# A change to a kernel

A Trainium2 kernel in Tile. Each change is traced through the code before it is run; then its result is given, and at the end why.

## The inputs

From the reference program:

~~~python
D_MODEL = 2048
BATCH = 1
SEQ = 256
DEPTH = 2
N_META = 16
EPS = 1e-6
NEG = -1e30
ATT_BLOCK = 128
SWA_HEADS = 16
SWA_KV_HEADS = 4
SWA_HEAD_DIM = 64
SWA_WINDOW = 128
MLA_HEADS = 16
MLA_Q_RANK = 512
MLA_KV_RANK = 256
MLA_NOPE_DIM = 64
MLA_ROPE_DIM = 32
MLA_V_DIM = 64
ROPE_THETA = 10000.0
REC_EXPAND = 128
REC_HEADS = D_MODEL // REC_EXPAND
REC_VDIM = D_MODEL // REC_HEADS
REC_CHUNK = 64
D_FF = 5632
CONV_WIDTH = 3
N_ATT_LAYERS = (DEPTH + 1) // 2
N_REC_LAYERS = DEPTH // 2
SWA_Q = SWA_HEADS * SWA_HEAD_DIM
SWA_KV = SWA_KV_HEADS * SWA_HEAD_DIM
ATT_IN = SWA_Q + 2 * SWA_KV + MLA_Q_RANK + MLA_KV_RANK + MLA_ROPE_DIM
ATT_OUT = SWA_Q + MLA_HEADS * MLA_V_DIM
REC_K = REC_HEADS * REC_EXPAND
REC_V = REC_HEADS * REC_VDIM
REC_IN = 2 * REC_K + 2 * REC_V
kernel_name = 'hybrid_swa_mla_hgrn2_convffn_meta'
_drawn_inputs = setup_inputs
def setup_inputs(seed: int = 0) -> dict:
    key = jax.random.key(seed)
    ks = jax.random.split(key, 24)
    f32 = jnp.float32
    def w(k, shape, fan_in):
        return jax.random.normal(k, shape, f32) * (fan_in ** -0.5)
    def gain(k, shape):
        return 1.0 + 0.02 * jax.random.normal(k, shape, f32)
    NA, NR = N_ATT_LAYERS, N_REC_LAYERS
    return {
        'x': jax.random.normal(ks[0], (BATCH, SEQ, D_MODEL), f32),
        'meta_tokens': jax.random.normal(ks[1], (N_META, D_MODEL), f32),
        'mix_norm': gain(ks[2], (DEPTH, D_MODEL)),
        'ffn_norm': gain(ks[3], (DEPTH, D_MODEL)),
        'final_norm': gain(ks[4], (D_MODEL,)),
        'att_w_in': w(ks[5], (NA, D_MODEL, ATT_IN), D_MODEL),
        'att_sinks': 0.5 * jax.random.normal(ks[6], (NA, SWA_HEADS), f32),
        'mla_q_norm': gain(ks[7], (NA, MLA_Q_RANK)),
        'mla_w_uq': w(ks[8], (NA, MLA_Q_RANK, MLA_HEADS * (MLA_NOPE_DIM + MLA_ROPE_DIM)), MLA_Q_RANK),
        'mla_kv_norm': gain(ks[9], (NA, MLA_KV_RANK)),
        'mla_w_ukv': w(ks[10], (NA, MLA_KV_RANK, MLA_HEADS * (MLA_NOPE_DIM + MLA_V_DIM)), MLA_KV_RANK),
        'att_w_out': w(ks[11], (NA, ATT_OUT, D_MODEL), ATT_OUT),
        'rec_w_in': w(ks[12], (NR, D_MODEL, REC_IN), D_MODEL),
        'rec_lower_bounds': jax.random.normal(ks[13], (NR, REC_K), f32),
        'rec_out_norm': gain(ks[14], (NR, REC_VDIM)),
        'rec_w_out': w(ks[15], (NR, REC_V, D_MODEL), REC_V),
        'ffn_w_up': w(ks[16], (DEPTH, D_MODEL, D_FF), D_MODEL),
        'ffn_w_gate': w(ks[17], (DEPTH, D_MODEL, D_FF), D_MODEL),
        'ffn_conv_w': w(ks[18], (DEPTH, CONV_WIDTH, D_FF), CONV_WIDTH),
        'ffn_conv_b': 0.01 * jax.random.normal(ks[19], (DEPTH, D_FF), f32),
        'ffn_w_down': w(ks[20], (DEPTH, D_FF, D_MODEL), D_FF),
    }
def setup_inputs(seed=0):
    import zlib
    import numpy as np
    out = dict(_drawn_inputs(seed))
    spreads = {}
    factors = {'mix_norm': 3.524,
     'final_norm': 8.204,
     'att_sinks': 64.0,
     'mla_q_norm': 8.0,
     'mla_kv_norm': 8.0,
     'rec_out_norm': 18.172,
     'ffn_conv_b': 39.971,
     'ffn_norm': 8.0}
    for name, (base, spread) in spreads.items():
        noise = np.random.default_rng([zlib.crc32(name.encode()), seed]).standard_normal(out[name].shape)
        drawn = base * np.exp(spread * noise) if base else spread * noise
        out[name] = jnp.asarray(drawn.astype(out[name].dtype))
    for name, factor in factors.items():
        out[name] = (out[name] * factor).astype(out[name].dtype)
    return out
~~~

## The kernel

This version passes the check below. Parts that the changes do not touch are left out, as marked.

~~~python
from contextlib import ExitStack
from itertools import chain
import concourse.bass as bass
import concourse.tile as tile
from concourse import mybir
from concourse._compat import with_exitstack
F = mybir.dt.float32
R = mybir.dt.float32r
U8 = mybir.dt.uint8
AF = mybir.ActivationFunctionType
OP = mybir.AluOpType
PSUM = bass.MemoryType.PSUM
P = 128
D = 2048
NK = D // P
NM = 16
T = 272
# ... lines 18 to 20 left out
KP = 4
CW = 256
@with_exitstack
def trunk_kernel(ctx, tc, x, meta_tokens, mix_norm, ffn_norm, final_norm, att_w_in, att_sinks,
# ... lines 25 to 27 left out
    V, S, G, PE = nc.vector, nc.scalar, nc.gpsimd, nc.tensor
    const = ctx.enter_context(tc.tile_pool(name="const", bufs=1))
    raws = ctx.enter_context(tc.tile_pool(name="raws", bufs=3))
    his = ctx.enter_context(tc.tile_pool(name="his", bufs=4))
    los = ctx.enter_context(tc.tile_pool(name="los", bufs=4))
    nrm = ctx.enter_context(tc.tile_pool(name="nrm", bufs=1))
    psm = ctx.enter_context(tc.tile_pool(name="psm", bufs=4, space=PSUM))
    psa = ctx.enter_context(tc.tile_pool(name="psa", bufs=1, space=PSUM))
    def exp_ln_tables(after=None):
# ... lines 37 to 41 left out
    ctx.enter_context(tc.manual_schedule(engines={mybir.EngineType.PE}))
    ident = const.tile([P, P], F, name="ident")
    G.memset(ident, 0.0)
    G.affine_select(ident, ident, pattern=[[-1, P]], compare_op=OP.not_equal, fill=1.0, base=0,
                    channel_multiplier=1)
    ones = const.tile([P, P], F, name="ones")
    G.memset(ones, 1.0)
    epsc = const.tile([P, 1], F, name="epsc")
    G.memset(epsc, EPS)
    hs = const.tile([P, NK, T], F, name="hs")
    xs = const.tile([P, NK, 2, T], R, name="xs")
    xh, xl = xs[:, :, 0, :], xs[:, :, 1, :]
    gains = const.tile([P, 71], F, name="gains")
    MIX, QN, KVN, RON, FFN = 0, 32, 36, 38, 39
    convs = const.tile([P, 2, 4, 44], F, name="convs")
    later = []
    def load_vectors(pool, rows, n, at_once=False):
        base = rows[0][1]
        g_n = pool.tile([n, P], F, name=f"g_n{base}")
        for src, r, k in rows:
            later.append(lambda src=src, r=r, k=k: nc.sync.dma_start(g_n[r - base:r - base + k, :], src))
            if at_once:
                later.pop()()
        def turn():
            pg = psm.tile([P, n], F, name="mm")
            PE.transpose(pg, g_n, ident[:n, :n])
            V.tensor_copy(gains[:, base:base + n], pg)
        return turn
    def load_convs(pool):
        c_n = pool.tile([88, 2, 2, P], F, name="c_n")
        later.extend([
            lambda: nc.sync.dma_start(c_n[:, :, 0], ffn_conv_w[:, 0:2].rearrange("l w (k p) -> (w k) l p", p=P)),
            lambda: nc.sync.dma_start(c_n[:44, :, 1], ffn_conv_w[:, 2].rearrange("l (k p) -> k l p", p=P)),
            lambda: nc.sync.dma_start(c_n[44:, :, 1], ffn_conv_b.rearrange("l (k p) -> k l p", p=P))])
        def turn():
            pc = psm.tile([P, 4, 88], F, name="mm")
            for i in range(4):
                PE.transpose(pc[:, i], c_n[:, i // 2, i % 2], ident[:88, :88])
            V.tensor_copy(convs.rearrange("p l w k -> p (l w k)"), pc.rearrange("p i k -> p (i k)"))
        return turn
    def spread(steps):
        for _ in steps:
            if later:
                later.pop(0)()
            yield
    turns_of = [0, 0]
    def fetch(w, k0, nk, c0, ncols=CW):
        raw = raws.tile([P, nk, ncols], F, name="raw")
        nc.sync.dma_start(raw, w[k0 * P:(k0 + nk) * P, c0:c0 + ncols].rearrange("(k p) c -> p k c", p=P))
        return raw
    def split(raw):
        hi = his.tile(list(raw.shape), R, name="hi")
        lo = los.tile(list(raw.shape), R, name="lo")
        S.copy(hi, raw)
        V.tensor_sub(lo, raw, hi.bitcast(F))
        return hi, lo
    def piece(w, k0, nk, c0, ncols=CW):
        return split(fetch(w, k0, nk, c0, ncols))
    def mm3(ps, wh, wl, mh, ml, start, stop):
# ... lines 101 to 111 stand in the diff
                    hi, lo = ws[o // per]
                    cs = slice((o % per) * P, (o % per + 1) * P)
                    mm3(p[:, :n], hi[:, k, cs], lo[:, k, cs], mh, ml, a + k == 0, a + k == nk - 1)
                yield
    def banks(n=2):
        return [psm.tile([P, T], F, name="mm") for _ in range(n)]
    def project(w, c0, k0, nk, mov, n):
        ps = banks()
        for _ in stream(ps, w, c0, k0, nk, mov, n):
            pass
        return ps
    def weave(main, filler):
        for n in main:
            for _ in range(n):
                next(filler, None)
    def drain(gen):
        for _ in gen:
            pass
    def movx(t0):
        return lambda k: (xh[:, k, t0:T], xl[:, k, t0:T])
    acc = nrm.tile([P, T], F, name="acc")
    def prep_hi(i, gcol, t0=0):
        S.activation(xh[:, i, t0:], hs[:, i, t0:], AF.Copy, scale=gains[:, gcol + i:gcol + i + 1])
    def prep_lo(i, gcol, t0=0):
        g = gains[:, gcol + i:gcol + i + 1]
        V.scalar_tensor_tensor(xl[:, i, t0:], hs[:, i, t0:], g, xh[:, i, t0:].bitcast(F), op0=OP.mult,
                               op1=OP.subtract)
    def prep(i, gcol, t0=0, adder=V):
        prep_hi(i, gcol, t0)
        prep_lo(i, gcol, t0)
        squares(hs[:, i, t0:], i == 0, t0, None, adder)
    def squares(src, first, t0=0, a=None, adder=V):
        a = acc if a is None else a
        n = src.shape[-1]
        if first:
            S.activation(a[:, t0:t0 + n], src, AF.Square)
            return
        sq = nrm.tile([P, T], F, name="sq", bufs=2)
        S.activation(sq[:, :n], src, AF.Square)
        adder.tensor_add(a[:, t0:t0 + n], a[:, t0:t0 + n], sq[:, :n])
    def rstd_of(dim, t0=0, a=None, name="rstd"):
        a = acc if a is None else a
        n = T - t0
        ps = psa.tile([P, T], F, name="s", bufs=2)
        PE.matmul(ps[:, :n], ones, a[:, t0:], start=True, stop=True)
        v = nrm.tile([P, T], F, name="nv")
        V.tensor_scalar(v[:, :n], ps[:, :n], 1.0 / dim, EPS, op0=OP.mult, op1=OP.add)
        y = nrm.tile([P, T], F, name=name)
        S.activation(y[:, t0:], v[:, :n], AF.Ln)
        S.activation(y[:, t0:], y[:, t0:], AF.Exp, scale=-0.5)
        w = nrm.tile([P, T], F, name="nw")
        V.tensor_mul(w[:, :n], y[:, t0:], y[:, t0:])
        V.tensor_mul(w[:, :n], w[:, :n], v[:, :n])
# ... lines 165 to 231 stand in the diff
            G.memset(m_swa, 0.0)
            for c in (0, 2):
                G.affine_select(m_swa[:, c], m_swa[:, c], pattern=[[-1, P]], compare_op=OP.is_ge, fill=NEG,
                                base=0, channel_multiplier=1)
            G.affine_select(m_swa[:, 1], m_swa[:, 1], pattern=[[1, P]], compare_op=OP.is_gt, fill=NEG,
                            base=0, channel_multiplier=-1)
            m_q2 = at.tile([P, 2, P], F, name="m_q2")
            G.memset(m_q2, 0.0)
            G.affine_select(m_q2[:, 1], m_q2[:, 1], pattern=[[-1, P]], compare_op=OP.is_ge, fill=NEG,
                            base=0, channel_multiplier=1)
            m_m3 = at.tile([P, T], F, name="m_m3")
            m_s3 = at.tile([P, 144], F, name="m_s3")
            def last_masks():
                keys, rel, tok = [at.tile([P, 384], F, name="sc", bufs=3) for _ in range(3)]
                G.iota(tok[:, :P].rearrange("p (a b) -> p a b", b=32), pattern=[[0, 4], [1, 32]], base=240,
                       channel_multiplier=0, allow_small_or_imprecise_dtypes=True)
                tokc = at.tile([P, 2], F, name="mx", bufs=4)[:, 0:1]
                V.scalar_tensor_tensor(tok[:, P:2 * P], ident, 1.0, tok[:, :P], op0=OP.mult, op1=OP.mult,
                                       accum_out=tokc)
                G.iota(keys[:, :T], pattern=[[1, T]], base=0, channel_multiplier=0,
                       allow_small_or_imprecise_dtypes=True)
                V.tensor_scalar(rel[:, :T], keys[:, :T], tokc, None, op0=OP.subtract)
                V.tensor_scalar(m_m3, rel[:, :T], 0.0, NEG, op0=OP.is_gt, op1=OP.mult)
                V.tensor_scalar(m_s3, rel[:, P:T], -127.0, NEG, op0=OP.is_lt, op1=OP.mult)
                V.tensor_add(m_s3, m_s3, m_m3[:, P:])
            sink = at.tile([P, 16], F, name="sink")
            nsink = at.tile([P, 16], F, name="nsink")
            sink3 = at.tile([P, 4], F, name="sink3")
            nsink3 = at.tile([P, 4], F, name="nsink3")
            oh = at.tile([P, 8, T], R, name="oh")
            ol = at.tile([P, 8, T], R, name="ol")
            qh = at.tile([P, 4, T], R, name="qh")
            ql = at.tile([P, 4, T], R, name="ql")
            ckv = at.tile([P, 2, T], F, name="ckv")
            kvh = at.tile([P, 2, 384], R, name="kvh")
            kvl = at.tile([P, 2, 384], R, name="kvl")
            cs = at.tile([P, 2, T], F, name="cs")
            swap = [(i + 16) % 32 for i in range(32)]
            kr = at.tile([P, 2, T], F, name="kr")
            qacc = at.tile([P, T], F, name="qacc")
# ... lines 272 to 277 stand in the diff
                    sc = at.tile([P, 384], F, name="sc", bufs=3)
                mx = at.tile([P, 2], F, name="mx", bufs=4)
                parts = [(0, n1), (n1, n)] if n2 else [(0, n1)]
                c = len(parts)
                for q, (a, b) in enumerate(parts):
                    m = mask[q] if isinstance(mask, tuple) else mask[:, a:b]
                    V.tensor_tensor_reduce(sc[:, a:b], ps[:, a:b], m, scale=1.0, scalar=-3e38,
                                           op0=OP.add, op1=OP.max, accum_out=mx[:, q:q + 1])
                nm = at.tile([P, 2], F, name="nm", bufs=4)
                if nsnk is not None:
                    V.tensor_scalar(nm[:, :c], mx[:, :c], -scale, nsnk, op0=OP.mult, op1=OP.min)
                else:
                    V.tensor_scalar(nm[:, :c], mx[:, :c], -scale, None, op0=OP.mult)
                sm = at.tile([P, 2], F, name="sm", bufs=4)
                for q, (a, b) in enumerate(parts):
                    S.activation(sc[:, a:b], sc[:, a:b], AF.Exp, scale=scale, bias=nm[:, q:q + 1],
                                 accum_out=sm[:, q:q + 1])
                if snk is not None:
                    es = at.tile([P, 2], F, name="es", bufs=4)
                    S.activation(es[:, :c], nm[:, :c], AF.Exp, bias=snk)
                    V.tensor_add(sm[:, :c], sm[:, :c], es[:, :c])
                ri = at.tile([P, 2], F, name="ri", bufs=4)
                V.reciprocal(ri[:, :c], sm[:, :c])
                for q, (a, b) in enumerate(parts):
                    V.tensor_scalar(sc[:, a:b], sc[:, a:b], ri[:, q:q + 1], None, op0=OP.mult)
                return sc
            def out_split(ps, h_ap, l_ap):
                S.copy(h_ap, ps)
                V.tensor_sub(l_ap, ps, h_ap.bitcast(F))
            def halves_out(po, h0, val, pieces):
                for c, (a, b, prob) in enumerate(pieces):
                    for pp in range(2):
                        PE.matmul(po[64 * pp:64 * pp + 64, a:b], val(c, h0 + pp), prob(h0 + pp), start=(c == 0),
                                  stop=(c == len(pieces) - 1), skip_group_check=True)
            def out_part(k0, nk, xs, g):
                ps = banks()
                yield from stream(ps, w_out, g * CW, k0, nk, xs, T)
                for o in range(2):
                    V.tensor_add(hs[:, 2 * g + o, :], hs[:, 2 * g + o, :], ps[o])
            halves = [out_part(0, 8, lambda k: (oh[:, k, :], ol[:, k, :]), g) for g in range(8)]
            quarters = [out_part(8, 4, lambda k: (xh[:, 8 + k, :], xl[:, 8 + k, :]), g) for g in range(8)]
            with tc.tile_pool(name="swa", bufs=1, reuse_waits="tile") as sw:
                ks = sw.tile([P, 2, 4, T], R, name="ks")
                vz = sw.tile([P, 3, 4, 64], F, name="vz")
                p3 = [sw.tile([P, 256], F, name=f"p3_{i}") for i in range(2)]
                for i in range(2):
                    G.memset(p3[i], 0.0)
# ... lines 325 to 345 stand in the diff
                scale = 64.0 ** -0.5
                qas = {}
                cqs = []
# ... lines 349 to 377 stand in the diff
                        yield
                def swa(j):
                    qa = qas[j]
                    pt_s = at.tile([P, 4, 416], F, name="pt_s", bufs=2)
                    p3t = sw.tile([P, 4, 16], F, name="p3t", bufs=2)
                    es = {}
                    def product(ps, q, j, a, b):
                        PE.matmul(ps, q, ks[:, 0, j, a:b], start=True, stop=False)
                        PE.matmul(ps, q, ks[:, 1, j, a:b], start=False, stop=True)
                    def scores(i):
                        h = 4 * j + i
                        ss = psa.tile([P, 384], F, name="s", bufs=2)
                        product(ss[:, :P], qa[:, i, :P], j, 0, P)
                        product(ss[:, P:], qa[:, i, P:256], j, 0, 256)
                        es[i] = softmax(ss, P, 256, m_swa.rearrange("p a b -> p (a b)"), scale,
                                        sink[:, h:h + 1], nsink[:, h:h + 1])
                    yield 3 if j else 6
                    s3 = psa.tile([P, 144], F, name="s", bufs=2)
                    product(s3, lasts[j].rearrange("p h t -> p (h t)"), j, P, T)
                    e3 = softmax(s3, 144, 0, m_s3, scale, sink3[:, j:j + 1], nsink3[:, j:j + 1], p3[j % 2])
                    scores(0)
                    yield 4
                    for i in range(4):
                        if i < 3:
                            scores(i + 1)
                            yield 2
                        if i == 0:
                            t3 = psa.tile([P, 2, P], F, name="t", bufs=2)
                            for k in range(2):
                                PE.transpose(t3[:, k, :], e3[:, k * P:(k + 1) * P], ident)
                            t3v = t3.rearrange("q k (h t) -> q k h t", t=32)[:, :, :, 16:]
                            S.copy(pt_s[:, :, 400:], t3v[:, 0])
                            S.copy(p3t, t3v[:, 1])
                        tt = psa.tile([P, 384], F, name="t", bufs=2)
                        for k in range(3):
                            PE.transpose(tt[:, k * P:(k + 1) * P], es[i][:, k * P:(k + 1) * P], ident)
                        S.copy(pt_s[:, i, 0:256], tt[:, 0:256])
                        V.tensor_copy(pt_s[:, i, 272:400], tt[:, 256:384])
                        yield 3
# ... lines 417 to 423 left out
                def latent_q(g):
                    ps = banks()
                    yield from stream(ps, w_in, 1536 + g * CW, 0, NK, movx(0), T)
                    for o in range(2):
                        cq = at.tile([P, T], F, name="cq", bufs=2) if g else ckv[:, o, :]
                        cqs.append(cq)
                        V.tensor_mul(cq, ps[o], rs)
                        squares(cq, g + o == 0, 0, qacc)
                def latent_q_norm():
                    rq = rstd_of(512, 0, qacc, "rq")
                    for c, cq in enumerate(cqs):
                        V.scalar_tensor_tensor(cq, cq, gains[:, QN + c:QN + c + 1], rq, op0=OP.mult, op1=OP.mult)
                        S.copy(qh[:, c, :], cq)
                        V.tensor_sub(ql[:, c, :], cq, qh[:, c, :].bitcast(F))
                def latent_kv():
                    ps = banks()
                    for n, _ in enumerate(stream(ps, w_in, 2048, 0, NK, movx(0), T)):
                        if n == 3:
                            latent_q_norm()
                        yield
                    for o in range(2):
                        V.tensor_mul(ckv[:, o, :], ps[o], rs)
                        squares(ckv[:, o, :], o == 0, 0, kvacc)
                def latent_kv_norm():
                    rkv = rstd_of(256, 0, kvacc, "rkv")
                    for o in range(2):
                        V.scalar_tensor_tensor(ckv[:, o, :], ckv[:, o, :], gains[:, KVN + o:KVN + o + 1],
                                               rkv, op0=OP.mult, op1=OP.mult)
                        S.copy(kvh[:, o, :T], ckv[:, o, :])
                        V.tensor_sub(kvl[:, o, :T], ckv[:, o, :], kvh[:, o, :T].bitcast(F))
                def rotary():
                    pr = psm.tile([P, T], F, name="mm")
                    for a in range(0, NK, 8):
                        raw = raws.tile([P, 8, 32], F, name="raw")
                        nc.sync.dma_start(raw, w_in[a * P:(a + 8) * P, 2304:2336].rearrange("(k p) c -> p k c", p=P))
                        wr = his.tile([P, 8, P], R, name="hi")
                        G.memset(wr[:, :, 64:].bitcast(F), 0.0)
                        S.copy(wr[:, :, 0:32], raw)
                        V.tensor_sub(wr[:, :, 32:64], raw, wr[:, :, 0:32].bitcast(F))
                        for k in range(8):
                            for n, m in enumerate((xh, xl)):
                                PE.matmul(pr, wr[:, k, :], m[:, a + k, :], start=(a + k + n == 0),
                                          stop=(a + k == NK - 1 and n == 1))
                            if k % 2:
                                yield
                        if a == 0:
                            latent_kv_norm()
                    S.copy(kr[0:32, 0, :], pr[32:64])
                    V.tensor_add(kr[0:32, 0, :], kr[0:32, 0, :], pr[0:32])
                    V.tensor_mul(kr[0:32, 0, :], kr[0:32, 0, :], rs[0:32])
                    V.stream_shuffle(kr[0:32, 1, :], kr[0:32, 0, :], swap)
# ... lines 475 to 489 stand in the diff
                    weave(swa(j), filler)
                for _ in filler:
                    next(halves[0], None)
            with tc.tile_pool(name="mla", bufs=1, reuse_waits="tile") as ml:
                p3 = [ml.tile([P, 384], F, name="mp3")] * 2
                km = [ml.tile([P, 4, T], F, name=f"km{i}") for i in range(2)]
                vz = [ml.tile([P, 3, 4, 64], F, name=f"mvz_{i}") for i in range(2)]
                for i in range(2):
                    G.memset(p3[i], 0.0)
                    S.copy(km[i][64:96], kr[0:32, 0:1, :].to_broadcast([32, 4, T]))
                scale = 96.0 ** -0.5
                qms = {}
                def heads(g):
                    b = g % 2
                    qms[g] = qm = ml.tile([P, 4, T], F, name="qm", bufs=2)
                    ps = banks(3 if g else 2)
                    if not g:
                        ps.append(psa.tile([P, T], F, name="t", bufs=2))
                    for a in range(0, 4, 2):
# ... lines 509 to 511 left out
                        hi = his.tile([P, 2, 384], R, name="hi")
                        lo = los.tile([P, 2, 384], R, name="lo")
                        rv = raw.rearrange("p k (h c) -> p k h c", c=96)
                        for d0, n in ((0, 64), (64, 32)):
                            d = slice(4 * d0, 4 * (d0 + n))
                            hv = hi[:, :, d].rearrange("p k (h c) -> p k h c", c=n)
                            S.copy(hv, rv[:, :, :, d0:d0 + n])
                            V.tensor_sub(lo[:, :, d].rearrange("p k (h c) -> p k h c", c=n), rv[:, :, :, d0:d0 + n],
                                         hv.bitcast(F))
                        for k in range(2):
                            for o in range(3):
                                d = slice(o * P, (o + 1) * P)
                                mm3(ps[o], hi[:, k, d], lo[:, k, d], qh[:, a + k, :], ql[:, a + k, :],
                                    a + k == 0, a + k == 3)
                            yield
                    for i in range(4):
                        a = slice(64 * (i % 2), 64 * (i % 2) + 64)
                        S.copy(qm[0:64, i, :], ps[i // 2][a])
# ... lines 530 to 532 left out
                    V.tensor_mul(t1, ps[2], cs[:, 0, :])
                    V.tensor_mul(t2, t2, cs[:, 1, :])
                    V.tensor_add(t1, t1, t2)
                    for i in range(4):
                        S.copy(qm[64:96, i, :], t1[32 * i:32 * i + 32])
                    raw = raws.tile([P, 2, 512], F, name="raw")
                    nc.sync.dma_start(raw, w_ukv[:, 512 * g:512 * (g + 1)].rearrange("(k p) c -> p k c", p=P))
                    hi = his.tile([P, 2, 2, 256], R, name="hi")
                    lo = los.tile([P, 2, 2, 256], R, name="lo")
                    rv = raw.rearrange("p k (h s d) -> p k s h d", s=2, d=64)
                    for s in range(2):
                        S.copy(hi[:, :, s, :].rearrange("p k (h d) -> p k h d", d=64), rv[:, :, s])
                        V.tensor_sub(lo[:, :, s, :].rearrange("p k (h d) -> p k h d", d=64), rv[:, :, s],
                                     hi[:, :, s, :].rearrange("p k (h d) -> p k h d", d=64).bitcast(F))
                    ps = banks()
                    for o in range(2):
                        for k in range(2):
                            mm3(ps[o], hi[:, k, 0, o * P:(o + 1) * P], lo[:, k, 0, o * P:(o + 1) * P],
# ... lines 551 to 610 left out
                drain(halves[0])
                for g, more in enumerate((halves[1:3], halves[3:5], halves[5:8], quarters)):
                    filler = chain(heads(g + 1) if g < 3 else (), *more)
                    weave(mla(g), filler)
                    drain(filler)
# ... lines 616 to 625 left out
    def ffn(l, t_a, t_u, t_x):
        na, nu = T - t_a, T - t_u
        rs = None
        lead = 2 if t_a == 0 else 0
        with tc.tile_pool(name=f"ffn{l}", bufs=2) as fp:
            for f0, nf in ((0, 12), (12, 12), (24, 12), (36, 8)):
                hh = fp.tile([P, 12, T], R, name="hh", bufs=1)
                hl = fp.tile([P, 12, T], R, name="hl", bufs=1)
                for f in range(0, nf, 2):
                    c0 = (f0 + f) * P
                    pa = project(ffn_w_gate[l], c0, 0, NK, movx(t_a), na)
                    if rs is None:
                        rs = rstd_of(D, t_x)
# ... lines 639 to 683 left out
    def recurrence():
# ... lines 685 to 687 left out
        w_in, w_out = rec_w_in[0], rec_w_out[0]
# ... lines 689 to 693 left out
        with tc.tile_pool(name="rec", bufs=1) as rp:
# ... lines 695 to 721 left out
            rs = [None]
# ... lines 723 to 740 left out
            def heads(pr):
                c0 = pr * CW
# ... lines 743 to 781 left out
                for n, _ in enumerate(stream(ps, w_in, 6144 + c0, 0, NK, movx(t_o), no)):
                    if n == 11:
                        for k0, k1 in ((0, 3), (3, 5)):
                            pt = psa.tile([P, 3, P], F, name="t", bufs=2)
# ... lines 786 to 911 left out
            drain(heads(0))
            for pr in range(8):
                filler = heads(pr + 1) if pr < 7 else chain(*[out_half(0, g) for g in range(8)])
                weave(mix(pr), filler)
                drain(filler)
            for g in range(8):
                drain(out_half(8, g))
    rows = {}
    unturned = []
    def turn_some():
        for c in unturned[:2]:
            pt = psa.tile([P, 2, P], F, name="t", bufs=2)
# ... lines 924 to 927 left out
    def up_both(c0):
        ps = [psm.tile([P, 512], F, name="mm") for _ in range(2)]
        for a in range(0, NK, KP):
            hi, lo = piece(ffn_w_up[1], a, KP, c0)
            for k in range(KP):
                for o in range(2):
                    cs = slice(o * P, (o + 1) * P)
# ... lines 935 to 939 left out
    def down_rows(g, f0, nf, hh, hl):
        on, gain = rows["on"], rows["gain"]
        cs = slice(512 * g, 512 * (g + 1))
        ps = [psm.tile([P, 512], F, name="mm") for _ in range(2)]
        final = f0 + nf == 44
        if not (final and g == 3):
            for a in range(0, nf, 2):
                hi, lo = piece(ffn_w_down[1], f0 + a, 2, 512 * g, 512)
# ... lines 948 to 952 left out
        else:
            ws = [piece(ffn_w_down[1], f0 + a, 2, 512 * g, 512) for a in range(0, nf, 2)]
        for b in range(2):
            if final and g == 3:
                t = slice(b * P, (b + 1) * P)
                for k in range(nf):
                    hi, lo = [w[:, k % 2, :] for w in ws[k // 2]]
# ... lines 960 to 968 left out
    def last_norm(b):
# ... lines 970 to 974 left out
        S.activation(r, r, AF.Exp, scale=-0.5)
# ... lines 976 to 979 left out
        for g in range(4):
            cs = slice(512 * g, 512 * (g + 1))
# ... lines 982 to 996 left out
    nc.sync.dma_start(gain, bass.AP(tensor=final_norm.tensor, offset=final_norm.offset, ap=[[0, P], [1, D]]))
# ... lines 998 to 1028 left out
~~~

## The check

Each version is built for the chip and then run in the instruction-level simulator with its race detector on. The run must end, and the outputs must be finite and agree with the reference within bounds. A version can fail by a data race, a semaphore race, a deadlock, NaN or inf, wrong values, a read of memory that it has not written, or a refusal by the build. The simulator fills memory that was never written with NaN and refuses most reads of bytes that still belong to an earlier tile. Tile gives a tile its slot at its first write; tiles of one tag take their slots in the order in which the code first writes them, while other ready work may be reordered; a deadlock over slots is found when the kernel is built.

## Change 1, to the kernel above

~~~diff
--- before.py
+++ after.py
@@ -101,11 +101,16 @@
         PE.matmul(ps, wh, mh, start=start, stop=False)
         PE.matmul(ps, wh, ml, start=False, stop=False)
         PE.matmul(ps, wl, mh, start=False, stop=stop)
-    def stream(ps, w, c0, k0, nk, mov, n):
+    def stream(ps, w, c0, k0, nk, mov, n, ahead=False):
         per = CW // P
+        def pieces(a):
+            return [piece(w, k0 + a, min(KP, nk - a), c0 + c * CW) for c in range(len(ps) // per)]
+        after = pieces(0) if ahead else None
         for a in range(0, nk, KP):
             b = min(KP, nk - a)
-            ws = [piece(w, k0 + a, b, c0 + c * CW) for c in range(len(ps) // per)]
+            ws = after if ahead else pieces(a)
+            if ahead and a + KP < nk:
+                after = pieces(a + KP)
             for k in range(b):
                 mh, ml = mov(a + k)
                 for o, p in enumerate(ps):
@@ -165,67 +170,8 @@
         V.tensor_scalar(w[:, :n], w[:, :n], -0.5, 1.5, op0=OP.mult, op1=OP.add)
         V.tensor_mul(y[:, t0:], y[:, t0:], w[:, :n])
         return y
-    with tc.tile_pool(name="start", bufs=1) as st:
-        m_n = st.tile([NM, D], F, name="m_n")
-        x_n = st.tile([P, 2, D], F, name="x_n")
-        def load(c):
-            cs = slice(c * 512, (c + 1) * 512)
-            for b in range(2):
-                nc.sync.dma_start(x_n[:, b, cs], x[0, b * P:(b + 1) * P, cs])
-        turn_mix = load_vectors(st, [(mix_norm.rearrange("l (k p) -> (l k) p", p=P), MIX, 32)], 32, True)
-        nc.scalar.dma_start(m_n, meta_tokens)
-        ps_kv = banks(4)
-        cuts = [0, 1, 2, *range(4, NK, 2)]
-        parts = {}
-        def fetch_kv(k):
-            n = min([c for c in cuts if c > k] + [NK]) - k
-            parts[k] = fetch(att_w_in[0], k, n, 1024, 512)
-        halves = {}
-        def highs(k):
-            halves[k] = his.tile(list(parts[k].shape), R, name="hi")
-            S.copy(halves[k], parts[k])
-        def lows(k):
-            lo = los.tile(list(parts[k].shape), R, name="lo")
-            V.tensor_sub(lo, parts[k], halves[k].bitcast(F))
-            parts[k] = halves[k], lo
-        def multiply(k):
-            k0 = max(c for c in cuts if c <= k)
-            hi, lo = parts[k0]
-            for o, p in enumerate(ps_kv):
-                cs = slice(o * P, (o + 1) * P)
-                mm3(p, hi[:, k - k0, cs], lo[:, k - k0, cs], xh[:, k, :], xl[:, k, :], k == 0, k == NK - 1)
-        load(0)
-        for k in cuts[:3]:
-            fetch_kv(k)
-        load(1)
-        E = mybir.EngineType
-        with tc.manual_schedule(engines={E.PE, E.DVE, E.Activation}):
-            turn_mix()
-            for i in range(NK + 3):
-                if i < NK:
-                    cs = slice(i * P, (i + 1) * P)
-                    ps = psa.tile([P, T], F, name="t", bufs=2)
-                    PE.transpose(ps[:, 0:NM], m_n[:, cs], ident[:NM, :NM])
-                    PE.transpose(ps[:, NM:NM + P], x_n[:, 0, cs], ident)
-                    PE.transpose(ps[:, NM + P:], x_n[:, 1, cs], ident)
-                    V.tensor_copy(hs[:, i, :], ps)
-                    prep_hi(i, MIX)
-                if 0 < i <= NK:
-                    prep_lo(i - 1, MIX)
-                    squares(hs[:, i - 1, :], i == 1, 0, None, G)
-                if i - 1 in halves:
-                    lows(i - 1)
-                if i in parts:
-                    highs(i)
-                    more = [c for c in cuts if c not in parts]
-                    if more:
-                        fetch_kv(more[0])
-                if i in (3, 7):
-                    load(i // 4 + 2)
-                if i >= 3:
-                    multiply(i - 3)
     def attention():
-        rs = rstd_of(D)
+        rs = None
         w_in, w_uq, w_ukv, w_out = att_w_in[0], mla_w_uq[0], mla_w_ukv[0], att_w_out[0]
         with tc.tile_pool(name="att", bufs=1, reuse_waits="tile") as at:
             m_swa = at.tile([P, 3, P], F, name="m_swa")
@@ -272,6 +218,102 @@
             kvacc = at.tile([P, T], F, name="kvacc")
             G.memset(kvh[:, :, T:].bitcast(F), 0.0)
             G.memset(kvl[:, :, T:].bitcast(F), 0.0)
+            turn_norms = load_vectors(at, [(mla_q_norm.rearrange("l (k p) -> (l k) p", p=P), QN, 4),
+                                           (mla_kv_norm.rearrange("l (k p) -> (l k) p", p=P), KVN, 2),
+                                           (rec_out_norm, RON, 1)], 7)
+            later.extend([
+                lambda: nc.sync.dma_start(sink, bass.AP(tensor=att_sinks.tensor, offset=att_sinks.offset,
+                                                        ap=[[0, P], [1, 16]])),
+                *[lambda r=r: nc.sync.dma_start(sink3[32 * r:32 * (r + 1), :],
+                                                bass.AP(tensor=att_sinks.tensor, offset=att_sinks.offset + r,
+                                                        ap=[[0, 32], [4, 4]])) for r in range(4)],
+                lambda: nc.sync.dma_start(cs, rope.rearrange("i p t -> p i t"))])
+            turns = [load_vectors(at, [(ffn_norm.rearrange("l (k p) -> (l k) p", p=P), FFN, 32)], 32),
+                     load_convs(at)]
+            ps_kv = banks(4)
+            E = mybir.EngineType
+            by_hand = {E.PE, E.DVE, E.Activation}
+            with tc.tile_pool(name="start", bufs=1) as st:
+                m_n = st.tile([P, 2, P], F, name="m_n")
+                x_n = st.tile([P, 2, D], F, name="x_n")
+                def load(c0, n):
+                    nc.sync.dma_start(x_n[:, :, c0:c0 + n], x[0, :, c0:c0 + n].rearrange("(b p) c -> p b c", b=2))
+                def idle():
+                    ps = psa.tile([P, P], F, name="s", bufs=2)
+                    PE.matmul(ps, ones, ones, start=True, stop=True)
+                turn_mix = load_vectors(st, [(mix_norm.rearrange("l (k p) -> (l k) p", p=P), MIX, 32)], 32, True)
+                nc.scalar.dma_start(m_n, meta_tokens.rearrange("(j t) (k p) -> (t k) j p", j=2, p=P))
+                cuts = [0, 1, 2, *range(4, NK, 2)]
+                parts, split_ = {}, {}
+                def fetch_kv(k):
+                    n = min([c for c in cuts if c > k] + [NK]) - k
+                    parts[k] = fetch(w_in, k, n, 1024, 512)
+                def highs(k):
+                    if k not in parts:
+                        return
+                    split_[k] = his.tile(list(parts[k].shape), R, name="hi")
+                    S.copy(split_[k], parts[k])
+                def lows(k):
+                    if k not in split_:
+                        return
+                    lo = los.tile(list(parts[k].shape), R, name="lo")
+                    V.tensor_sub(lo, parts[k], split_[k].bitcast(F))
+                    parts[k] = split_.pop(k), lo
+                    rest = [c for c in cuts if c not in parts]
+                    if rest:
+                        fetch_kv(rest[0])
+                def multiply(k):
+                    k0 = max(c for c in cuts if c <= k)
+                    hi, lo = parts[k0]
+                    for o, p in enumerate(ps_kv):
+                        cols = slice(o * P, (o + 1) * P)
+                        mm3(p, hi[:, k - k0, cols], lo[:, k - k0, cols], xh[:, k, :], xl[:, k, :], k == 0, k == NK - 1)
+                load(0, 256)
+                fetch_kv(0)
+                load(256, 256)
+                fetch_kv(1)
+                fetch_kv(2)
+                load(512, 512)
+                with tc.manual_schedule(engines=by_hand):
+                    for _ in range(4):
+                        idle()
+                    turn_mix()
+                    for j in range(2):
+                        ps = psa.tile([P, 8, NK], F, name="t", bufs=2)
+                        PE.transpose(ps.rearrange("p t k -> p (t k)"), m_n[:, j, :], ident)
+                        V.tensor_copy(hs[:, :, 8 * j:8 * j + 8], ps.rearrange("p t k -> p k t"))
+                    for i in range(NK + 2):
+                        if i < NK:
+                            cols = slice(i * P, (i + 1) * P)
+                            ps = psa.tile([P, 2, P], F, name="t", bufs=2)
+                            for b in range(2):
+                                PE.transpose(ps[:, b, :], x_n[:, b, cols], ident)
+                            V.tensor_copy(hs[:, i, NM:], ps.rearrange("p b t -> p (b t)"))
+                            prep_hi(i, MIX)
+                            if i < 2:
+                                idle()
+                                idle()
+                        if 0 < i <= NK:
+                            prep_lo(i - 1, MIX)
+                            squares(hs[:, i - 1, :], i == 1, 0, None, V if i > 14 else G)
+                        if i < 6:
+                            lows(i - 1)
+                            highs(i)
+                        else:
+                            lows(i)
+                        if i >= 5:
+                            highs(i + 1)
+                        if i in (1, 5):
+                            load((i // 4 + 2) * 512, 512)
+                        if i == 6:
+                            last_masks()
+                        if i == 11:
+                            for n, v in ((nsink, sink), (nsink3, sink3)):
+                                V.tensor_scalar(n, v, -1.0, None, op0=OP.mult)
+                        if i > 3 and later:
+                            later.pop(0)()
+                        if i >= 2:
+                            multiply(i - 2)
             def softmax(ps, n1, n2, mask, scale, snk, nsnk, sc=None):
                 n = n1 + n2
                 if sc is None:
@@ -325,21 +367,23 @@
                 vt = [at.tile([P, 384], F, name="sc", bufs=3) for _ in range(2)]
                 for o in range(2):
                     G.memset(vt[o][:, T:], 0.0)
-                    V.tensor_mul(vt[o][:, :T], ps_kv[2 + o], rs)
-                for o in range(2):
-                    kf = at.tile([P, T], F, name="cq", bufs=2)
-                    V.tensor_mul(kf, ps_kv[o], rs)
-                    for jh in range(2):
-                        a = slice(jh * 64, jh * 64 + 64)
-                        j = 2 * o + jh
-                        S.copy(ks[a, 0, j, :], kf[a])
-                        G.tensor_sub(ks[a, 1, j, :], kf[a], ks[a, 0, j, :].bitcast(F))
-                for p in range(2):
-                    a, b = slice(p * 64, p * 64 + 64), slice(64 - p * 64, 128 - p * 64)
-                    nc.gpsimd.dma_start(ks[b, :, p::2, :], ks[a, :, p::2, :])
+                def keys():
+                    kfs = [at.tile([P, T], F, name="cq", bufs=2) for _ in range(2)]
+                    for o in range(2):
+                        V.tensor_mul(kfs[o], ps_kv[o], rs)
+                        for jh in range(2):
+                            a = slice(jh * 64, jh * 64 + 64)
+                            j = 2 * o + jh
+                            S.copy(ks[a, 0, j, :], kfs[o][a])
+                            G.tensor_sub(ks[a, 1, j, :], kfs[o][a], ks[a, 0, j, :].bitcast(F))
+                    for o in range(2):
+                        V.tensor_mul(vt[o][:, :T], ps_kv[2 + o], rs)
+                    for p in range(2):
+                        a, b = slice(p * 64, p * 64 + 64), slice(64 - p * 64, 128 - p * 64)
+                        nc.gpsimd.dma_start(ks[b, :, p::2, :], ks[a, :, p::2, :])
                 def values():
                     for o in range(2):
-                        pt = psa.tile([P, 3, P], F, name="t", bufs=2)
+                        pt = psa.tile([P, 3, P], F, name="s", bufs=2)
                         for k in range(3):
                             PE.transpose(pt[:, k, :], vt[o][:, k * P:(k + 1) * P], ident)
                         S.copy(vz[:, :, 2 * o:2 * o + 2, :], pt.rearrange("q k (j d) -> q k j d", d=64))
@@ -349,29 +393,18 @@
                 lasts = {}
                 def queries(j, ps=None):
                     ps = ps or banks()
-                    yield from stream(ps, w_in, j * CW, 0, NK, movx(0), T)
+                    yield from stream(ps, w_in, j * CW, 0, NK, movx(0), T, j < 2)
                     qas[j] = qa = sw.tile([P, 4, T], R, name="qa", bufs=2)
-                    for o in range(2):
-                        qf = at.tile([P, T], F, name="cq", bufs=2)
-                        V.tensor_mul(qf, ps[o], rs)
+                    qfs = [at.tile([P, T], F, name="cq", bufs=2) for _ in range(2)]
+                    for o in range(2):
+                        V.tensor_mul(qfs[o], ps[o], rs)
+                    for o in range(2):
                         for p in range(2):
                             a, b = slice(p * 64, p * 64 + 64), slice(64 - p * 64, 128 - p * 64)
-                            S.copy(qa[a, 2 * o + p, :], qf[a])
-                            V.tensor_sub(qa[b, 2 * o + p, :], qf[a], qa[a, 2 * o + p, :].bitcast(F))
+                            S.copy(qa[a, 2 * o + p, :], qfs[o][a])
+                            V.tensor_sub(qa[b, 2 * o + p, :], qfs[o][a], qa[a, 2 * o + p, :].bitcast(F))
                     lasts[j] = sw.tile([P, 4, 32], R, name="qlast", bufs=2)
                     S.copy(lasts[j], qa[:, :, 240:].bitcast(F))
-                turn_norms = load_vectors(sw, [(mla_q_norm.rearrange("l (k p) -> (l k) p", p=P), QN, 4),
-                                               (mla_kv_norm.rearrange("l (k p) -> (l k) p", p=P), KVN, 2),
-                                               (rec_out_norm, RON, 1)], 7)
-                later.extend([
-                    lambda: nc.sync.dma_start(sink, bass.AP(tensor=att_sinks.tensor, offset=att_sinks.offset,
-                                                            ap=[[0, P], [1, 16]])),
-                    *[lambda r=r: nc.sync.dma_start(sink3[32 * r:32 * (r + 1), :],
-                                                    bass.AP(tensor=att_sinks.tensor, offset=att_sinks.offset + r,
-                                                            ap=[[0, 32], [4, 4]])) for r in range(4)],
-                    lambda: nc.sync.dma_start(cs, rope.rearrange("i p t -> p i t"))])
-                turns = [load_vectors(sw, [(ffn_norm.rearrange("l (k p) -> (l k) p", p=P), FFN, 32)], 32),
-                         load_convs(sw)]
                 def turned():
                     for t in turns:
                         t()
@@ -475,15 +508,27 @@
                     for i in range(2):
                         V.tensor_mul(kr[0:32, i, :], kr[0:32, i, :], cs[0:32, i, :])
                     V.tensor_add(kr[0:32, 0, :], kr[0:32, 0, :], kr[0:32, 1, :])
-                drain(spread(queries(0, [psa.tile([P, T], F, name="t", bufs=2) for _ in range(2)])))
-                for a, b in ((sink, nsink), (sink3, nsink3)):
-                    V.tensor_scalar(b, a, -1.0, None, op0=OP.mult)
-                values()
-                turn_norms()
-                last_masks()
+                def at_steps(steps, calls):
+                    for n, _ in enumerate(steps):
+                        if n in calls:
+                            calls[n]()
+                        yield
+                with tc.manual_schedule(engines=by_hand):
+                    first = queries(0, [psa.tile([P, T], F, name="t", bufs=2) for _ in range(2)])
+                    second = queries(1)
+                    for n in range(NK):
+                        next(first)
+                        if later:
+                            later.pop(0)()
+                        if n == 1:
+                            rs = rstd_of(D)
+                        if n == 5:
+                            keys()
+                    next(second)
+                    drain(first)
                 turns_of[:] = [0, 2]
-                filler = chain(queries(1), latent_q(0), queries(2), turned(), queries(3), latent_q(1), latent_kv(),
-                               rotary())
+                filler = chain(at_steps(second, {1: values, 6: turn_norms}), latent_q(0), queries(2), turned(),
+                               queries(3), latent_q(1), latent_kv(), rotary())
                 for j in range(4):
                     while j not in qas:
                         next(filler)
~~~

### Trace

1. The diff, in order.
 - `stream` gains `ahead`, so pieces of tags `raw`, `hi`, `lo` are made one block earlier.
 - The old `start` block goes, and `rs = None` opens `attention`.
 - The new `start` block sits inside pool `at`. It holds `m_n` [128,2,128], `x_n`, `idle` (tag `s`), `ps_kv` (four `mm` banks), hand order on PE, DVE and Activation, `last_masks` at trip 6, `nsink`/`nsink3` at trip 11, and pops of `later` from trip 4.
 - `keys()` wraps the key and value scaling, and `values` moves to tag `s`.
 - `queries` allocates both `qfs` first and passes `j < 2`. The `later` entries move up from pool `sw` to `at`.
 - The end drives `first` and `second` by hand, with `at_steps` for `values` and `turn_norms`.

2. `stream` with `ahead`: does a block use the right weights? For nk=16, `after` is block 0. At a=0, `ws` is block 0 and `after` becomes block 4. At a=8, `ws` is block 8 and `after` block 12. At a=12 the test `a + KP < nk` is 16<16, so no fetch follows. Two `ps` over `per`=2 give one piece per block, so at most two `hi` and two `lo` of one stream are held, under four slots.

3. Meta tokens: `"(j t) (k p) -> (t k) j p"` with j=2 has t=8 and k=16. The stride of t is 2048 and of k is 128, and 16*128=2048, so (t k) is one step of 128, count 128. The transpose gives `ps[p, t, k]`, and `"p t k -> p k t"` into `hs[:, :, 8*j:8*j+8]` puts token 8j+t in chunk k. All 16 columns are written for j=0 and 1 before trip 0 reads `hs[:, 0, 0:]`. The 256 remaining columns come from `x_n`. Every engine pair here is ordered by Tile's own dependencies.

4. Columns of `x_n`: trips 0 to 3 need columns 0 to 511, loaded up front in two parts, and trips 4 to 7 need 512 to 1023, also up front. Trip 1 calls `load((0+2)*512, 512)`, which covers 1024 to 1535 for trips 8 to 11. Trip 5 calls `load(1536, 512)` for trips 12 to 15. Every transpose has a writer issued earlier.

5. Could the split order read a missing part or lock the slots?
 - `highs(0)`, `highs(1)` and `highs(2)` run at trips 0, 1, 2. `lows(0)` at trip 1 fetches 4, `lows(1)` fetches 6, `lows(2)` at trip 3 fetches 8.
 - `highs(4)` runs at trip 4, `lows(4)` and `highs(6)` at trip 5, then `lows(6)` at 6, `highs(8)` at 7, and so on to `highs(14)` at 13 and `lows(14)` at 14.
 - `multiply(14)` is at trip 16 and `multiply(15)` at 17. `multiply(4)` at trip 6 follows `lows(4)` at 5.
 - The fifth `hi`, part 6, reuses the slot of part 0, whose only multiply was in trip 2. No cycle forms here.

6. PSUM: `turn_mix` takes an `mm` slot and is copied out before `multiply(0)` first writes `ps_kv`, so four `mm` banks suffice. `idle` results are unread tiles in tag `s`, freed after their matmul. Tags `s` and `t` with two slots each and four `mm` make eight banks, which the Trainium skill's PSUM page gives per partition.

7. Masks at trip 6: `last_masks` writes the `iota` parts of `tok` and `keys` before reading them, then fills `m_m3` and `m_s3`. All reads there have writers.

8. Who writes `sink` and `sink3` before `V.tensor_scalar(n, v, -1.0, ...)` at trip 11? The only writers are entries of `later`. The list fills in this order:
 - indices 0, 1, 2 are the three rows of `turn_norms`;
 - 3 is `sink`;
 - 4 to 7 are `sink3` for r=0, 1, 2, 3;
 - 8 is `cs`, 9 is `ffn_norm`, and 10 to 12 are the conv loads.

 The `mix_norm` load is appended last and removed at once by `later.pop()()`, which takes the end of the list, so the front is unchanged.

9. The pops: `if i > 3 and later: later.pop(0)()` stands after the `if i == 11` block in the loop body. Trip 4 issues index 0, trip 5 index 1, trip 6 index 2, trip 7 index 3 (`sink`), trip 8 index 4 (r=0), trip 9 index 5 (r=1), trip 10 index 6 (r=2). At trip 11 the negation is emitted first, and only then index 7 (r=3). So partitions 96 to 127 of `sink3` have no writer before the Vector instruction reads all 128 partitions of it.

10. Could a line close that? Dependencies follow the traced order, so the later DMA of r=3 is a write after the read and is made to wait for it. No memset of `sink3` is printed. Extra entries ahead in `later`, if a left-out line added any, would only postpone r=3. The old code negated after `drain(spread(queries(0,...)))`, when sixteen pops had emptied the list; that separation is gone. `sink3` lies in `at`, and the read bytes were never written under that name. The 32 bad rows of `nsink3` are the fourth head's rows in `softmax` for `s3`, used as `nsnk` in `V.tensor_scalar(nm..., op1=OP.min)`.

11. Remaining places, briefly. `rs` is set at n=1 and `keys()` runs at n=5, before `queries` multiplies by it. `ps_kv` is released in `keys()`, before `next(second)` takes two `mm` banks. `vt` is read by `values` on the second filler step, inside the six that `swa(0)` asks for before its first `scores`, so the `sc` slots come free. `turn_norms` reads `g_n` long after its three loads.

12. Weighing: the read of `sink3[96:128]` in trip 11 is fixed by the traced order and holds on every schedule, and nothing earlier fails. NaN in `nsink3` would be its consequence, so the expected first failure is the read of never-written memory, with NaN on the way as the close alternative.

Verdict before the run: it reads memory that it has not written, or goes out of bounds (chance of passing: 5 in 100).

### Result

The version read memory that it had not written, or went out of bounds.

~~~text
RuntimeError: Attempt to read data for sbuf tensor sink3_116 (id: 20) accessed memory that's partially uninitialized
~~~

## Trying a fix

Step 9 found this fault: `sink3_116` is the `sink3` tile, and its uninitialized part is partitions 96 to 127, whose r=3 load leaves `later` only after trip 11's negation. The negation must follow that pop; trip 12 is the first trip that does.

~~~diff
--- before.py
+++ after.py
@@ -308,5 +308,5 @@
                         if i == 6:
                             last_masks()
-                        if i == 11:
+                        if i == 12:
                             for n, v in ((nsink, sink), (nsink3, sink3)):
                                 V.tensor_scalar(n, v, -1.0, None, op0=OP.mult)
~~~

Trips 4 to 11 issue indices 0 to 7, so by trip 12 all of `sink` and `sink3` has a writer, and Tile makes both negations wait for it. No tile or slot is added. A left-out line that put one more entry ahead in `later` would break the count. Trips 12 to 16 still empty the list. A second fault hidden behind the first, in the hand-ordered `queries` or `keys`, is the larger risk. Chance of passing: 88 in 100.

The patched version passed the check.

The run confirms that negating at trip 12 puts every `sink` and `sink3` load first; the patched version was not run on a chip. The patch cures the fault, emits both negations one trip later and adds no wait beyond the needed ones. Queuing the sink entries ahead of the `turn_norms` rows was another place. The forecast's condition on one more entry ahead in `later` holds, and the pass shows that no left-out line adds one there.

## Why change 1 failed

Tile takes dependencies from the traced order, so a load issued after a read is made to follow that read, whatever the schedule. Before the change, `drain(spread(queries(0,...)))` had emptied `later` before the negations were traced.

A chip could be harmed: by the code, `nsink3` rows 96 to 127 would hold the negation of stale bytes, used as `nsnk` with `OP.min` in the softmax (not run). The resulting `nm` enters both exponentials and cancels in the normalisation, so the values go wrong only where those bytes make an exponential overflow or underflow.

The trace in hindsight. The verdict was right. Steps 8 and 9 decided it, and they hold.

Step 10 is false in "when sixteen pops had emptied the list": the old list had thirteen entries (three norm rows, `sink`, four `sink3`, `cs`, `ffn_norm`, three conv loads), so thirteen pops emptied it in sixteen steps.

The result settles step 10's doubt whether an unseen line wrote those rows: none did. The patched version supports the closings of steps 2 to 7 and 11, whose lines it keeps. Step 10's remark on extra entries in left-out lines is a true conditional that the verdict did not need. Step 1 is loose in placing `ps_kv` in the `start` block: `ps_kv = banks(4)` stands just before that pool is opened.

To carry over. When a use moves into a loop that also issues deferred loads one per trip, index the queue in append order and check that the last load the use needs is popped before the use is emitted, counting the pop's place within the trip.
